# A change to a kernel

A Trainium2 kernel in raw Bass. Each change is traced through the code before it is run; then its result is given, and at the end why.

## The inputs

From the reference program:

~~~python
D_MODEL = 1024
BATCH = 1
SEQ = 512
DEPTH = 2
GRID_W = 64
CTX_LEN = 256
N_EVEN = (DEPTH + 1) // 2
N_ODD = DEPTH // 2
MLA_HEADS = 8
MLA_Q_RANK = 384
MLA_KV_RANK = 256
MLA_NOPE = 64
MLA_ROPE = 32
MLA_V = 64
MLA_QK = MLA_NOPE + MLA_ROPE
GQA_HEADS = 8
GQA_KV_HEADS = 2
GQA_DIM = 64
EVEN_SPLITS = (MLA_Q_RANK, MLA_KV_RANK, MLA_ROPE, GQA_HEADS * GQA_DIM,
               GQA_KV_HEADS * GQA_DIM, GQA_KV_HEADS * GQA_DIM)
EVEN_IN = sum(EVEN_SPLITS)
EVEN_MIX = MLA_HEADS * MLA_V + GQA_HEADS * GQA_DIM
MLSTM_HEADS = 8
MLSTM_QK = 64
MLSTM_V = 128
MLSTM_CONV = 3
MLSTM_CHUNK = 64
ODD_SPLITS = (2 * MLSTM_HEADS * MLSTM_QK, MLSTM_HEADS * MLSTM_V, MLSTM_HEADS * MLSTM_V, 4 * MLSTM_HEADS)
ODD_IN = sum(ODD_SPLITS)
D_FF = 2816
FFN_CONV = 3
Q_BLOCK = 128
ROPE_THETA = 10000.0
EPS = 1e-6
HEAD_DIM = 64
ATTN_HEADS = 8
KV_HEADS = 2
Q_PER_KV = ATTN_HEADS // KV_HEADS
ATTN_WIDTH = ATTN_HEADS * HEAD_DIM
KV_WIDTH = KV_HEADS * HEAD_DIM
WINDOW = 128
BLOCK = 128
def setup_inputs(seed=0):
    out = dict(first_inputs(seed))
    for name, value in second_inputs(seed + 1).items():
        if name != "x":
            out[name + "_2"] = value
    return out
def setup_inputs(seed=0):
    import zlib
    import numpy as np
    out = dict(_drawn_inputs(seed))
    spreads = {}
    factors = {'norm1_g': 4.199,
     'norm2_g': 2.668,
     'ffn_conv_b': 8.0,
     'mla_qa_g': 8.0,
     'mla_w_qb': 2.957,
     'mla_kva_g': 8.0,
     'mla_q_g': 8.0,
     'mla_k_g': 8.0,
     'gqa_q_g': 8.0,
     'gqa_k_g': 8.0,
     'ml_conv_b': 40.434,
     'ml_out_g': 6.998,
     'b_mod_2': 3.332,
     'g_post_2': 8.046,
     'sink_2': 24.367,
     'conv_b_2': 8.0}
    for name, (base, spread) in spreads.items():
        noise = np.random.default_rng([zlib.crc32(name.encode()), seed]).standard_normal(out[name].shape)
        drawn = base * np.exp(spread * noise) if base else spread * noise
        out[name] = __import__('jax').numpy.asarray(drawn.astype(out[name].dtype))
    for name, factor in factors.items():
        out[name] = (out[name] * factor).astype(out[name].dtype)
    return out
~~~

## The kernel

This version passes the check below. Parts that the changes do not touch are left out, as marked.

~~~python
from contextlib import ExitStack
import numpy as np
import concourse.bass as bass
from concourse import mybir
F32 = mybir.dt.float32
F32R = mybir.dt.float32r
ALU = mybir.AluOpType
AF = mybir.ActivationFunctionType
AX = mybir.AxisListType.X
P = 128
D = 1024
KD = D // P
CTX, LAT = 256, 512
TOK = CTX + LAT
HEADS = 8
FF = 2816
FT = FF // P
GROUPS = [(0, 6), (6, 12), (12, 18), (18, 22)]
EPS = 1e-6
MASKED = -1e30
NRING = 4
AHEAD = 2
POOL_LO = (1, 3, 5)
PARAMS = {}
# ... lines 25 to 34 left out
NPARAM = _n
class Job:
    def __init__(self, kind, src, layer, k, cols, row=0, **more):
        self.kind, self.src, self.layer, self.k, self.cols, self.row = kind, src, layer, k, cols, row
        self.m = sum(c[1] for c in cols)
        self.t0 = more.pop("t0", 0)
        self.more = more
        self.n = None
        self.sq = None
def stream(jobs):
    return ("jobs", jobs)
def ada_jobs(src, layer, blk, a, b):
    return [Job("ada", src, layer, 2, [(c * 4 * P, 4 * P)], row=q * 2 * P, blk=blk, group=c, q=q)
            for c in range(a // 4, b // 4) for q in range(KD // 2)]
def mixed(main, extra, per=1):
    out, extra = [], list(extra)
    for j in main:
        out.append(j)
        out += extra[:per]
        extra = extra[per:]
    return out + extra
def ffn_jobs(layer, t0):
    out = []
    for g, (a, b) in enumerate(GROUPS):
        for i in range(a, b):
            out.append(Job("gate", "ffn_w_up", layer, KD, [(i * P, P)], t0=t0, i=i, g=g, at=i - a))
            out.append(Job("val", "ffn_w_up", layer, KD, [(FF + i * P, P)], t0=t0, i=i, g=g, at=i - a))
        for m in range(KD):
            out.append(Job("addx", "ffn_w_down", layer, b - a, [(m * P, P)], row=a * P, t0=t0, col=m,
                           blk=layer, gate=40, rhs="hid", step=("down", layer, g, m)))
    return out
# ... lines 66 to 172 left out
def conv_halves(t0):
    return [(0, LAT)] if t0 else [(0, CTX), (CTX, TOK)]
def segs(t0):
    return [(0, 0, LAT)] if t0 else [(1, 0, CTX), (0, CTX, TOK)]
class Steps:
    def __init__(self):
        self.at, self.known, self.sems = {}, False, {}
    def __call__(self, *key):
        name, value = self.at[key] if self.known else ("dve_done", 0)
        return self.sems[name], value
class Engine:
    def __init__(self, eng, name, steps):
        self.eng, self.name, self.steps = eng, name, steps
        self.count = 0
        self.seen = {}
    def wait_ge(self, sem, value):
        if value > self.seen.get(id(sem), 0):
            self.eng.wait_ge(sem, value)
            self.seen[id(sem)] = value
    def own(self):
        return self.steps.sems[self.name], self.count
    def mark(self, *key):
        self.count += 1
        self.also(*key)
        return self.steps.sems[self.name], 1
    def also(self, *key):
        if key:
            self.steps.at[key] = (self.name, self.count)
def build_program(nc, dram, step):
# ... lines 202 to 205 left out
    def sb(name, shape, off, dt=F32):
        return nc.alloc_sbuf_tensor_at(name, shape, dt, offset=base + int(off * kb))
    X = sb("X", [P, KD, TOK], 0)
    HH = sb("HH", [P, KD, TOK], 24, F32R)
    HL = sb("HL", [P, KD, TOK], 48, F32R)
    RAW = sb("RAW", [P, NRING, KD * P], 72)
    WL = sb("WL", [P, NRING, KD * P], 72, F32R)
    WH = sb("WH", [P, NRING, KD * P], 88, F32R)
    DH = sb("DH", [P, 6, TOK], 104, F32R)
    DL = sb("DL", [P, 6, TOK], 122, F32R)
    T = [sb(f"T{i}", [P, TOK], 173 + 3 * i)[:, :] for i in range(6)]
    TR = sb("TR", [P, 4, LAT], 191)
    rope = {"G": (TR[:, 0, :], TR[:, 1, :]), "M": (TR[0:96, 2, :], TR[0:96, 3, :])}
    CONST = sb("CONST", [P, 7, P], 199)
    IDENT, ONES, BLK64, ROTG, ROTM, GE, LE = (CONST[:, i, :] for i in range(7))
    PAR = sb("PAR", [P, NPARAM], 202.5)
    MOD = sb("MOD", [P, 288], 202.5 + (NPARAM * 4 + 31) // 32 / 32)
    rest = 202.5 + (NPARAM * 4 + 31) // 32 / 32 + 1.125
    AB = sb("AB", [P, 2, KD], rest)
    STAT = sb("STAT", [P, 64], rest + 0.0625)
    CVF = sb("CVF", [P, 2, KD, 2], rest + 0.3125)
    CV4 = sb("CV4", [P, 2, KD, 4], rest + 0.4375, F32R)
    NE = sb("NE", [P, 4, 64], rest + 0.6875)
    assert base + (rest + 1.6875) * kb <= 229344, rest
    EPSC = STAT[:, 60:61]
    AR = [sb(f"AR{i}", [4, 4 * P], (137, 150)[i])[:, :] for i in range(2)]
    CQ = sb("CQ", [P, 3, TOK], 140)
    CKV = sb("CKV", [P, 2, TOK], 149)
    VM = sb("VM", [P, 6, 512], 140)
    GQ = sb("GQ", [P, 4, TOK], 155)
    GK = sb("GK", [P, 1, TOK], 167)
    VG = sb("VG", [P, 6, P], 170)
    MQ = sb("MQ", [96, HEADS, TOK], 24)
    MK = sb("MK", [96, HEADS, TOK], 48)
    OT = sb("OT", [P, 6, D], 104)
    KR = T[5]
    RT_GQ = sb("RT_GQ", [P, LAT], 104)
    RT_MQ = sb("RT_MQ", [P, LAT], 152)
    LH = sb("LH", [P, KD, LAT], 24, F32R)
    LL = sb("LL", [P, KD, LAT], 48, F32R)
    TX = [sb(f"TX{i}", [P, TOK], o)[:, :] for i, o in enumerate((40, 43, 64, 67))]
    LQ = sb("LQ", [P, 4, LAT], 104)
    LK = sb("LK", [P, 4, TOK], 112)
    MV = sb("MV", [P, 6, D], 124)
    OS = sb("OS", [P, KD, LAT], 148)
    GR = sb("GR", [64, 3, TOK], 164)
    SQT = sb("SQT", [P, 4, TOK], 104)
    SK = sb("SK", [P, 1, TOK], 116)
    SV = sb("SV", [P, 6, P], 119)
    GA = sb("GA", [P, 4, TOK], 122)
    UF = sb("UF", [P, 2, TOK], 134)
    SGF = sb("SGF", [P, 2, TOK], 140)
    CV = sb("CV", [P, 2, TOK], 146)
    Y = sb("Y", [P, 2, TOK], 152)
    OS2 = sb("OS2", [P, 6, 512], 158)
    FV = sb("FV", [P, 6, 512], 24)
    FTT = sb("FTT", [P, 2, TOK], 36)
    DFL = sb("DFL", [P, 2, 4, LAT], 48)
    DFC = sb("DFC", [P, 2, 2, CTX], 64)
    DFW = sb("DFW", [P, 4, P], 68)
    YB = sb("YB", [P, KD, TOK], 104)
    ring_of = dict(CQ=CQ, CKV=CKV, GQ=GQ, GK=GK, VG=VG, MQ=MQ, VM=VM, MV=MV, SQT=SQT, SK=SK, SV=SV, GA=GA,
                   UF=UF, SGF=SGF, CV=CV)
    pairs = [ctx.enter_context(nc.psum_tensor(f"pair{i}", [P, D], F32)) for i in range(3)]
    side = [ctx.enter_context(nc.psum_tensor(f"side{i}", [P, LAT], F32)) for i in range(2)]
    def sem(name):
        return ctx.enter_context(nc.semaphore(name))
# ... lines 273 to 284 left out
    def par(name, i=0, p=P):
        c = PARAMS[name] + i
        return PAR[0:p, c:c + 1]
    def par2(name, p=4):
        return PAR[0:p, PARAMS[name]:PARAMS[name] + 2]
    def squares(j):
        return j.kind == "kh" or (j.kind == "qk" and "norm" in j.more)
    def vrow(j):
        return T[j.alt] if j.layer == 0 and j.src in ("att_w_in", "mla_w_kvb") else T[2 + j.alt]
    def modcol(blk):
        return [0, 96, 192, 240][blk]
    def modv(blk, m, s):
        c = modcol(blk) + 2 * m + s
        return MOD[:, c:c + 1]
    def attn_units(which):
        units = []
        def unit(**kw):
            units.append(kw)
        if which == "even":
            for h in range(HEADS):
                for qt in range(6):
                    L = CTX if qt < 2 else TOK
                    unit(q=MQ[:, h, qt * P:qt * P + P], k=[(0, MK[:, h, 0:L])], L=L, v=[VM[:, i, h * 64:h * 64 + 64] for i in range(L // P)],
                         dst=OT[:, qt, h * 64:h * 64 + 64], masks=[], sink=None)
            for h in range(HEADS):
                b = 64 * (h // 4)
                for qt in range(6):
                    L = CTX if qt < 2 else TOK
                    unit(q=GQ[b:b + 64, h % 4, qt * P:qt * P + P], k=[(0, GK[b:b + 64, 0, 0:L])], L=L,
                         v=[VG[:, i, b:b + 64] for i in range(L // P)],
                         dst=OT[:, qt, 512 + h * 64:512 + h * 64 + 64], masks=[], sink=None)
        else:
            l = int(which[3])
            for h in range(HEADS):
                b = 64 * (h // 4)
                for qt in range(0 if l == 0 else 2, 6):
                    masks = []
                    tiles = [0, 1]
                    if qt >= 2:
                        near = [i for i in (qt - 1, qt, qt + 1) if 2 <= i < 6]
                        for n, i in enumerate(near):
                            if i == qt - 1:
                                masks.append((CTX + n * P, GE))
                            if i == qt + 1:
                                masks.append((CTX + n * P, LE))
                        tiles += near
                    ks = [(0, SK[b:b + 64, 0, 0:CTX])]
                    if qt >= 2:
                        ks.append((CTX, SK[b:b + 64, 0, near[0] * P:near[-1] * P + P]))
                    unit(q=SQT[b:b + 64, h % 4, (qt * P - (0 if l == 0 else CTX)):(qt * P - (0 if l == 0 else CTX)) + P], k=ks, L=len(tiles) * P,
                         v=[SV[:, i, b:b + 64] for i in tiles], dst=OS2[:, qt, h * 64:h * 64 + 64],
                         masks=masks, sink=par("sink", l * HEADS + h))
        return units
    def ln_exp(act, dst, src, dim, key):
        n = dst.shape[0]
        act.wait_ge(*act.own())
        nc.scalar.activation(dst, src, AF.Ln, bias=EPSC[0:n, :], scale=1.0 / dim).then_inc(*act.mark(*(key + ("ln",))))
        act.wait_ge(*act.own())
        nc.scalar.activation(dst, dst, AF.Exp, scale=-0.5).then_inc(*act.mark(*(key)))
    def mA(u):
        return (T[0], T[1]) if u % 2 == 0 else (T[2], T[3])
    def mPT(u):
        return (T[4], T[5])[u % 2]
    def mG(d):
        return TX[d]
    def fkey(l):
        return max(j.n for j in jobs if j.kind == "gc" and j.layer == l)
    def mlstm_pe(pe, mm, take, free, uses):
        for i in range(4):
            take(2)
            pe.wait_ge(*step("nrows"))
            for r in range(2):
                ins = nc.tensor.transpose(pairs[2][:, r * 64:r * 64 + 64], GR[0:64, 1 + r, CTX + i * P:CTX + i * P + P], IDENT[0:64, 0:64])
            ins.then_inc(*pe.mark("ncols", i))
            free[2] = [("ncolread", i)]
        pe.wait_ge(*step("psum_read", max(j.n for j in jobs if j.kind == "osig")))
        def scores(u):
            h, j = u // 4, u % 4
            if j == 0:
                for d in range(2):
                    pr = uses[0] % 2
                    uses[0] += 1
                    take(pr)
                    r = 32 * d + h
                    for c in (0, 512):
                        e = min(TOK, c + 512)
                        ins = mm(pairs[pr][:, c:e], IDENT[0:64, r:r + 1].to_broadcast([64, P]), GR[0:64, 0, c:e], start=True, stop=True)
                    ins.then_inc(*pe.mark("g", h, d))
                    free[pr] = [("gread", h, d)]
            pr = uses[0] % 2
            uses[0] += 1
            take(pr)
            b = 64 * (h % 2)
            for c in (0, 512):
                e = min(TOK, c + 512)
                ins = mm(pairs[pr][:, c:e], LQ[b:b + 64, h // 2, j * P:j * P + P], LK[b:b + 64, h // 2, c:e], start=True, stop=True)
            ins.then_inc(*pe.mark("ms", u))
            free[pr] = [("decayed", u)]
        def turn(u):
            h, j = u // 4, u % 4
            take(2)
            pe.wait_ge(*step("diags", u))
            f, b = mA(u)
            for i in range(6):
                c = i * P if i < 3 else 512 + (i - 3) * P
                parts = []
                if i < 2 or i - 2 <= j:
                    parts.append((f, 0))
                if i < 2 or i - 2 >= j:
                    parts.append((b, 1))
                for n, (a, d) in enumerate(parts):
                    ins = mm(pairs[2][:, c:c + P], a[:, i * P:i * P + P], TX[3][:, (2 * (u % 2) + d) * P:(2 * (u % 2) + d + 1) * P],
                             start=n == 0, stop=n == len(parts) - 1)
            ins.then_inc(*pe.mark("mpt", u))
            free[2] = [("mpta", u), ("mptb", u)]
        def pv(u):
            h, j = u // 4, u % 4
            bank = f"side{h % 2}"
            if j == 0:
                take(bank)
            pe.wait_ge(*step("mpta", u))
            pe.wait_ge(*step("mptb", u))
            for i in range(6):
                ins = mm(side[h % 2][:, j * P:j * P + P], MV[:, i, h * P:h * P + P], mPT(u)[:, i * P:i * P + P], start=i == 0, stop=i == 5)
            ins.then_inc(*pe.mark("mpv", u))
            if j == 3:
                free[bank] = [("hnorm", h)]
        def readout(h):
            take(2)
            pe.wait_ge(*step("hsq", h))
            ins = mm(pairs[2][:, 0:LAT], ONES, TX[2][:, 0:LAT], start=True, stop=True)
            ins.then_inc(*pe.mark("hss", h))
            free[2] = [("hrstd", h, "ln")]
        n = 4 * HEADS
        scores(0)
        scores(1)
        turn(0)
        for u in range(n):
            if u + 2 < n:
                scores(u + 2)
            if u + 1 < n:
                turn(u + 1)
            pv(u)
            if u % 4 == 1 and u > 4:
                readout(u // 4 - 1)
        readout(HEADS - 1)
    def prev_val(j, back):
        i, l = j.more["i"] - back, j.layer
        return (l, i) if i >= 0 else ((l - 1, FT + i) if l else (0, 0))
    def mlstm_act(act, A, uses):
        act.wait_ge(*step("gates_ready"))
        for i in range(4):
            act.wait_ge(*step("ncols", i))
            act.wait_ge(*act.own())
            A(TX[2][:, LAT + i * 128 // 2:LAT + i * 64 + 64], pairs[2][:, 0:64], AF.Copy, scale=1.0).then_inc(*act.mark())
            act.wait_ge(*act.own())
            A(T[i][:, 0:64], pairs[2][:, 64:128], AF.Exp).then_inc(*act.mark("ncolread", i))
            act.wait_ge(*act.own())
            A(NE[:, i, :], T[i][:, 0:64], AF.Copy, scale=1.0).then_inc(*act.mark("ne", i))
        def nM(j, d, h):
            c = LAT + j * 64 + 32 * d + h
            return TX[2][:, c:c + 1]
        pr_of = {}
        def plan_uses(u):
            if u % 4 == 0:
                pr_of[("g", u // 4, 0)] = uses[0] % 2
                pr_of[("g", u // 4, 1)] = (uses[0] + 1) % 2
                uses[0] += 2
            pr_of[u] = uses[0] % 2
            uses[0] += 1
        def gcopy(h):
            for d in range(2):
                act.wait_ge(*step("g", h, d))
                if h >= 1:
                    act.wait_ge(*step("dmask", 4 * h - 1))
                act.wait_ge(*act.own())
                A(mG(d), pairs[pr_of[("g", h, d)]][:, 0:TOK], AF.Copy, scale=1.0).then_inc(*act.mark("gread", h, d))
        def decays(u):
            h, j = u // 4, u % 4
            f, b = mA(u)
            if u >= 2:
                act.wait_ge(*step("mpt", u - 2))
            G0, G1 = mG(0), mG(1)
            dg = CTX + P * j
            act.wait_ge(*act.own())
            A(f[:, 0:dg], G0[:, 0:dg], AF.Exp, bias=nM(j, 0, h)).then_inc(*act.mark())
            act.wait_ge(*act.own())
            A(b[:, 0:CTX], G1[:, 0:CTX], AF.Exp, bias=nM(j, 1, h)).then_inc(*act.mark())
            if j < 3:
                act.wait_ge(*act.own())
                A(b[:, dg + P:TOK], G1[:, dg + P:TOK], AF.Exp, bias=nM(j, 1, h)).then_inc(*act.mark())
            act.wait_ge(*step("dmask", u))
            act.wait_ge(*act.own())
            A(f[:, dg:dg + P], f[:, dg:dg + P], AF.Exp, bias=nM(j, 0, h)).then_inc(*act.mark())
            act.wait_ge(*act.own())
            A(b[:, dg:dg + P], b[:, dg:dg + P], AF.Exp, bias=nM(j, 1, h)).then_inc(*act.mark("decay", u))
        def evict(u):
            act.wait_ge(*step("mpt", u))
            if u >= 2:
                act.wait_ge(*step("mpv", u - 2))
            act.wait_ge(*act.own())
            A(mPT(u)[:, 0:3 * P], pairs[2][:, 0:3 * P], AF.Copy, scale=1.0).then_inc(*act.mark("mpta", u))
        def readout(h, part):
            if part == 0:
                act.wait_ge(*step("mpv", 4 * h + 3))
                if h >= 1:
                    act.wait_ge(*step("hfin", h - 1))
                act.wait_ge(*act.own())
                A(TX[2][:, 0:LAT], side[h % 2][:, :], AF.Square).then_inc(*act.mark("hsq", h))
            elif part == 1:
                act.wait_ge(*step("hss", h))
                ln_exp(act, TX[2][:, 0:LAT], pairs[2][:, 0:LAT], P, ("hrstd", h))
            else:
                act.wait_ge(*step("hmul", h))
                act.wait_ge(*act.own())
                nc.scalar.copy(LH[:, h, :], TX[2][:, 0:LAT]).then_inc(*act.mark("hhi", h))
        n = 4 * HEADS
        def prep(u):
            plan_uses(u)
            if u % 4 == 0:
                gcopy(u // 4)
            decays(u)
        prep(0)
        prep(1)
        evict(0)
        for u in range(n):
            if u + 2 < n:
                prep(u + 2)
            if u + 1 < n:
                evict(u + 1)
            if u % 4 == 0 and u >= 4:
                readout(u // 4 - 1, 0)
            if u % 4 == 1 and u >= 4:
                readout(u // 4 - 1, 1)
            if u % 4 == 2 and u >= 4:
                readout(u // 4 - 1, 2)
        for part in range(3):
            readout(HEADS - 1, part)
    def mlstm_dve(dve, V, uses):
        TT, STT, TS = V.tensor_tensor, V.scalar_tensor_tensor, V.tensor_scalar
        dve.wait_ge(*step("softplus"))
        dve.wait_ge(*step("mlsilu", 7))
        F, S2 = T[0][0:64, :], T[1][0:64, :]
        dve.wait_ge(*dve.own())
        STT(F, GR[:, 1, :], 0.0, T[5][0:64, :], ALU.min, ALU.subtract).then_inc(*dve.mark())
        dve.wait_ge(*dve.own())
        V.memset(T[4][0:64, :], 1.0).then_inc(*dve.mark())
        one = T[4]
        dve.wait_ge(*dve.own())
        V.tensor_tensor_scan(S2[0:32, :], one[0:32, :], F[0:32, :], 0.0, ALU.mult, ALU.add).then_inc(*dve.mark())
        dve.wait_ge(*dve.own())
        V.tensor_tensor_scan(S2[32:64, CTX - 1::-1], one[32:64, 0:CTX], F[32:64, CTX - 1::-1], 0.0, ALU.mult, ALU.add).then_inc(*dve.mark())
        dve.wait_ge(*dve.own())
        V.tensor_tensor_scan(S2[32:64, TOK - 1:CTX - 1:-1], one[32:64, 0:LAT], F[32:64, TOK - 1:CTX - 1:-1], S2[32:64, 0:1], ALU.mult, ALU.add).then_inc(*dve.mark())
        G, M = GR[:, 0, :], T[0][0:64, :]
        dve.wait_ge(*dve.own())
        TT(G, G, S2, ALU.subtract).then_inc(*dve.mark())
        dve.wait_ge(*dve.own())
        V.tensor_tensor_scan(M[0:32, :], G[0:32, :], G[0:32, :], 0.0, ALU.max, ALU.max).then_inc(*dve.mark())
        dve.wait_ge(*dve.own())
        V.tensor_tensor_scan(M[32:64, CTX - 1::-1], G[32:64, CTX - 1::-1], G[32:64, CTX - 1::-1], 0.0, ALU.max, ALU.max).then_inc(*dve.mark())
        dve.wait_ge(*dve.own())
        V.tensor_tensor_scan(M[32:64, TOK - 1:CTX - 1:-1], G[32:64, TOK - 1:CTX - 1:-1], G[32:64, TOK - 1:CTX - 1:-1], M[32:64, 0:1], ALU.max, ALU.max).then_inc(*dve.mark())
        dve.wait_ge(*dve.own())
        TS(GR[:, 1, :], M, -1.0, None, ALU.mult).then_inc(*dve.mark())
        dve.wait_ge(*dve.own())
        TT(GR[:, 2, :], GR[:, 1, :], S2, ALU.subtract).then_inc(*dve.mark("nrows"))
        dve.also("gates_ready")
        dve.wait_ge(*step("ne", 3))
        pr_of = {}
        cnt = [uses[0]]
        def plan_uses(u):
            if u % 4 == 0:
                cnt[0] += 2
            pr_of[u] = cnt[0] % 2
            cnt[0] += 1
        def masks(u):
            h, j = u // 4, u % 4
            plan_uses(u)
            f, b = mA(u)
            dg = CTX + P * j
            if j == 0:
                dve.wait_ge(*step("gread", h, 1))
            if u >= 2:
                dve.wait_ge(*step("mpt", u - 2))
            dve.wait_ge(*dve.own())
            TT(f[:, dg:dg + P], mG(0)[:, dg:dg + P], LE, ALU.add).then_inc(*dve.mark())
            dve.wait_ge(*dve.own())
            TT(b[:, dg:dg + P], mG(1)[:, dg:dg + P], GE, ALU.add).then_inc(*dve.mark("dmask", u))
        def weigh(u):
            h, j = u // 4, u % 4
            f, b = mA(u)
            dg = CTX + P * j
            st = 16 * (u % 3)
            S = pairs[pr_of[u]]
            c = [STAT[:, st + i:st + i + 1] for i in range(6)]
            dve.wait_ge(*step("ms", u))
            dve.wait_ge(*step("decay", u))
            ttr = V.tensor_tensor_reduce
            kw = dict(scale=0.125, scalar=0.0, op0=ALU.mult, op1=ALU.add)
            dve.wait_ge(*dve.own())
            ttr(out=f[:, 0:dg + P], in0=f[:, 0:dg + P], in1=S[:, 0:dg + P], accum_out=c[0], **kw).then_inc(*dve.mark())
            dve.wait_ge(*dve.own())
            ttr(out=b[:, 0:CTX], in0=b[:, 0:CTX], in1=S[:, 0:CTX], accum_out=c[1], **kw).then_inc(*dve.mark())
            dve.wait_ge(*dve.own())
            ttr(out=b[:, dg:TOK], in0=b[:, dg:TOK], in1=S[:, dg:TOK], accum_out=c[2], **kw).then_inc(*dve.mark("decayed", u))
            dve.wait_ge(*dve.own())
            TT(c[1], c[1], c[2], ALU.add).then_inc(*dve.mark())
            both, size = STAT[:, st:st + 2], STAT[:, st + 3:st + 5]
            dve.wait_ge(*dve.own())
            STT(size, both, -1.0, both, ALU.mult, ALU.max).then_inc(*dve.mark())
            dve.wait_ge(*dve.own())
            TT(size, size, NE[:, j, h:h + 33:32], ALU.max).then_inc(*dve.mark())
            dve.wait_ge(*dve.own())
            V.reciprocal(STAT[:, st + 5:st + 7], STAT[:, st + 3:st + 5]).then_inc(*dve.mark())
            if u >= 2:
                dve.wait_ge(*step("mpt", u - 2))
            for d in range(2):
                q = (2 * (u % 2) + d) * P
                dve.wait_ge(*dve.own())
                TS(TX[3][:, q:q + P], IDENT, STAT[:, st + 5 + d:st + 6 + d], None, ALU.mult).then_inc(*dve.mark(*(("diags", u) if d else ("diag0", u))))
        def evict(u):
            dve.wait_ge(*step("mpt", u))
            if u >= 2:
                dve.wait_ge(*step("mpv", u - 2))
            dve.wait_ge(*dve.own())
            V.tensor_copy(mPT(u)[:, 3 * P:6 * P], pairs[2][:, 512:512 + 3 * P]).then_inc(*dve.mark("mptb", u))
        def readout(h):
            dve.wait_ge(*step("hrstd", h))
            R = TX[2][:, 0:LAT]
            dve.wait_ge(*dve.own())
            STT(R, side[h % 2][:, :], par("out_g", h), R, ALU.mult, ALU.mult).then_inc(*dve.mark("hnorm", h))
            dve.wait_ge(*dve.own())
            TT(R, R, OS[:, h, :], ALU.mult).then_inc(*dve.mark("hmul", h))
            dve.wait_ge(*step("hhi", h))
            dve.wait_ge(*dve.own())
            TT(LL[:, h, :], R, LH[:, h, :].bitcast(F32), ALU.subtract).then_inc(*dve.mark("hmix", h))
            dve.also("hfin", h)
        n = 4 * HEADS
        masks(0)
        weigh(0)
        masks(1)
        weigh(1)
        evict(0)
        for u in range(n):
            if u + 2 < n:
                masks(u + 2)
                weigh(u + 2)
            if u + 1 < n:
                evict(u + 1)
            if u % 4 == 2 and u >= 4:
                readout(u // 4 - 1)
        readout(HEADS - 1)
        uses[0] = cnt[0]
    @block.tensor
    def _(eng):
        pe = Engine(eng, "pe_done", step)
        free = {}
        uses = [0]
        mm = nc.tensor.matmul
        state = {"hready": [], "first": True}
        def take(bank):
            for key in free.pop(bank, []):
                pe.wait_ge(*step(*key))
        def job(j):
            s = j.n % NRING
            wh, wl = ([t[:, s, k * j.m:(k + 1) * j.m] for k in range(j.k)] for t in (WH, WL))
            if j.kind == "ada":
                q, b = j.more["q"], 0 if j.src == "ada_w" else 1
                if j.n == 0:
                    pe.wait_ge(*step("cvec"))
                if q == 0:
                    take("side1")
                pe.wait_ge(*step("lo", j.n))
                for k in range(j.k):
                    c = CV4[:, b, q * j.k + k, :]
                    mm(side[1][0:4, :], c, wh[k], start=q == 0 and k == 0, stop=False)
                    ins = mm(side[1][0:4, :], c, wl[k], start=False, stop=q == KD // 2 - 1 and k == j.k - 1)
                free["side1"] = [("arow", j.more["blk"], j.more["group"])]
                ins.then_inc(*pe.mark("mm", j.n))
                return
            pr = uses[0] % 2
            uses[0] += 1
            take(pr)
            pe.wait_ge(*step("lo", j.n))
            out = pairs[pr]
            src = j.more.get("rhs", "h")
            lo = j.more.get("lo", 0)
            if src == "hid":
                rh, rl = DH, DL
            elif src == "hl":
                rh, rl = LH, LL
            else:
                rh, rl = HH, HL
            off = 0 if src == "hl" or (src == "hid" and j.t0) else j.t0
            n = TOK - j.t0
            for c in range(0, n, 512):
                e = min(n, c + 512)
                for k in range(j.k):
                    pe_wait_rhs(j, src, k + lo)
                    a, b = rh[:, lo + k, off + c:off + e], rl[:, lo + k, off + c:off + e]
                    mm(out[0:j.m, c:e], wh[k], a, start=k == 0, stop=False)
                    mm(out[0:j.m, c:e], wh[k], b, start=False, stop=False)
                    ins = mm(out[0:j.m, c:e], wl[k], a, start=False, stop=k == j.k - 1)
            ins.then_inc(*pe.mark("mm", j.n))
            free[pr] = [("psum_read", j.n)]
            j.pair = pr
        def pe_wait_rhs(j, src, k):
            if src == "hid" and j.kind == "addx":
                pe.wait_ge(*step("hid", j.layer, j.more["step"][2], k))
            elif src == "hid":
                pe.wait_ge(*step("low", k))
            else:
                for key in state["hready"]:
                    pe.wait_ge(*step(*key, k))
        def sums(sq, ones, n, rows, key, wait):
            take(2)
            pe.wait_ge(*step(*wait))
            for c in range(0, n, 512):
                e = min(n, c + 512)
                ins = mm(pairs[2][0:rows, c:e], ones[0:rows, 0:rows], sq[0:rows, c:e], start=True, stop=True)
            ins.then_inc(*pe.mark(*key))
        for p in phases:
            if p[0] == "cvec":
                pe.wait_ge(consts_loaded, 16 * 4)
            elif p[0] == "jobs":
                js = p[1]
                for stage, j in staged(js):
                    if stage == 0:
                        job(j)
                    if stage == 1:
                        if j.kind == "ada":
                            key = j.more["blk"], j.more["group"]
                            take(2)
                            pe.wait_ge(*step("arow", *key))
                            for f in range(4):
                                ins = mm(pairs[2][:, 2 * f:2 * f + 2], AR[key[0] > 0][:, f * P:f * P + P], par2("sel"), start=True, stop=True)
                            ins.then_inc(*pe.mark("acol", *key))
                            free[2] = [("mod",) + (key[0], 4 * key[1])]
                        if j.kind == "qk" and "norm" in j.more:
                            sums(T[j.alt], BLK64 if j.more["norm"] == "BLK64" else ONES, TOK, j.m, ("ss", j.n), ("sq", j.n))
                            free[2] = [("rstd", j.n, "ln")]
                        if j.kind == "tokmaj":
                            take(2)
                            pe.wait_ge(*step("vrow", j.n))
                            for i in range(6):
                                ins = nc.tensor.transpose(pairs[2][:, i * P:i * P + P], vrow(j)[:, i * P:i * P + P], IDENT)
                            ins.then_inc(*pe.mark("vturn", j.n))
                            free[2] = [("vdone", j.n)]
                        if j.kind == "kh":
                            sums(T[j.alt], ONES, TOK, 96, ("ss", j.n), ("sq", j.n))
                            free[2] = [("rstd", j.n, "ln")]
                    if stage == 2:
                        if (j.kind == "qk") or j.kind == "krope":
                            take("side0")
                            pe.wait_ge(*step("scaled", j.n))
                            b = KR[0:96, :] if j.kind == "krope" else ring_of[j.more["dst"]][0:j.m, j.more["at"], :]
                            lat0 = CTX - j.t0
                            rot = ROTM if j.kind == "krope" or j.more["rope"] == "M" else ROTG
                            ins = mm(side[0][0:j.m, :], rot[0:j.m, 0:j.m], b[:, lat0:lat0 + LAT], start=True, stop=True)
                            ins.then_inc(*pe.mark("rot", j.n))
                            free["side0"] = [("rotread", j.n)]
            elif p[0] == "norm":
                q = p[1]
                n = TOK - q["t0"]
                sums(T[2], ONES, n, P, ("nss", q["id"]), ("nacc", q["id"]))
                free[2] = [("nrstd", q["id"], "ln")]
                state["hready"] = [("hlo", q["id"])]
            elif p[0] == "lownorm":
                for name, sqs in (("cq", 3), ("ckv", 2)):
                    take(2)
                    for k in range(sqs):
                        pe.wait_ge(*step("lsq", name, k))
                        for c in (0, 512):
                            e = min(TOK, c + 512)
                            ins = mm(pairs[2][:, c:e], ONES, T[k][:, c:e], start=k == 0, stop=k == sqs - 1, skip_group_check=True)
                    ins.then_inc(*pe.mark("lss", name))
                    free[2] = [("lrstd", name, "ln")]
            elif p[0] == "attn":
                units = attn_units(p[1])
                w = p[1]
                pe.wait_ge(*step("ready", w))
                pe.wait_ge(*step("ready_act", w))
                def scores(u):
                    x = units[u]
                    pr = uses[0] % 2
                    uses[0] += 1
                    take(pr)
                    out = pairs[pr]
                    pieces = []
                    for c0, k in x["k"]:
                        n = k.shape[-1]
                        edges = {512 - c0} | {e - c0 for m in x["masks"] for e in (m[0], m[0] + P)}
                        cuts = sorted(c for c in edges if 0 < c < n)
                        for a, b in zip([0] + cuts, cuts + [n]):
                            pieces.append((c0 + a, c0 + b, k[:, a:b]))
                    for a, b, k in pieces:
                        ms = [m for m in x["masks"] if a <= m[0] < b]
                        ins = mm(out[:, a:b], x["q"], k, start=True, stop=not ms)
                        for c, mask in ms:
                            ins = mm(out[:, c:c + P], IDENT, mask, start=False, stop=True)
                    ins.then_inc(*pe.mark("s", w, u))
                    free[pr] = [("exp", w, u)]
                def turn(u):
                    x = units[u]
                    nt = x["L"] // P
                    half = nt - nt // 2
                    take(2)
                    pe.wait_ge(*step("exp", w, u))
                    for i in range(nt):
                        c = i * P if i < half else 512 + (i - half) * P
                        ins = nc.tensor.transpose(pairs[2][:, c:c + P], T[u % 2][:, i * P:i * P + P], IDENT)
                    ins.then_inc(*pe.mark("pt", w, u))
                    free[2] = [("pta", w, u), ("ptb", w, u)]
                def pv(u):
                    x = units[u]
                    take(f"side{u % 2}")
                    pe.wait_ge(*step("pta", w, u))
                    pe.wait_ge(*step("ptb", w, u))
                    nt = x["L"] // P
                    for i in range(nt):
                        ins = mm(side[u % 2][:, 0:64], T[2 + u % 2][:, i * P:i * P + P], x["v"][i], start=i == 0, stop=i == nt - 1)
                    ins.then_inc(*pe.mark("pv", w, u))
                    free[f"side{u % 2}"] = [("o", w, u)]
                scores(0)
                scores(1)
                turn(0)
                for u in range(len(units)):
                    if u + 2 < len(units):
                        scores(u + 2)
                    if u + 1 < len(units):
                        turn(u + 1)
                    pv(u)
            elif p[0] == "turn":
                q = p[1]
                src = OT if q["tiles"] == 8 else OS2
                pe.wait_ge(*step("attn_end", q["id"]))
                for qt in range(q["q0"], 6):
                    for half in range(q["tiles"] // 4):
                        pr = uses[0] % 2
                        uses[0] += 1
                        take(pr)
                        for i in range(4):
                            f = half * 4 + i
                            ins = nc.tensor.transpose(pairs[pr][:, i * P:i * P + P], src[:, qt, f * P:f * P + P], IDENT)
                        ins.then_inc(*pe.mark("ot", q["id"], qt, half))
                        free[pr] = [("otread", q["id"], qt, half)]
                state["hready"] = [("hturn", q["id"])] if q["tiles"] == 8 else []
            elif p[0] == "mlstm":
                mlstm_pe(pe, mm, take, free, uses)
                state["hready"] = [("hmix",)]
# ... lines 836 to 886 left out
    def _(eng):
        act = Engine(eng, "act_done", step)
        A = nc.scalar.activation
        nsplit = [0]
        def split():
            if nsplit[0] == len(jobs):
                return
            j = jobs[nsplit[0]]
            nsplit[0] += 1
            act.wait_ge(w_loaded[j.n % NRING], 16 * (j.n // NRING + 1))
            c = j.k * j.m
            act.wait_ge(*act.own())
            nc.scalar.copy(WH[:, j.n % NRING, 0:c], RAW[:, j.n % NRING, 0:c]).then_inc(*act.mark("hi", j.n))
# ... lines 900 to 1004 left out
        def square(q, k):
            n = TOK - q["t0"]
            if k >= 3:
                act.wait_ge(*step("nacc", q["id"], k - 2))
            act.wait_ge(*act.own())
            A(T[k % 2 if k else 2][:, 0:n], X[:, k, q["t0"]:TOK], AF.Square).then_inc(*act.mark("nsq", q["id"], k))
        def mlsilu(i):
            act.wait_ge(*step("mlconv", i))
            if i < 4:
                act.wait_ge(*act.own())
                A(LQ[:, i, :], T[i % 2][:, 0:LAT], AF.Silu).then_inc(*act.mark("mlsilu", i))
            else:
                act.wait_ge(*act.own())
                A(LK[:, i - 4, :], T[i % 2], AF.Silu).then_inc(*act.mark("mlsilu", i))
        act.wait_ge(consts_loaded, 16 * 4)
        uses = [0]
        for pi, p in enumerate(phases):
# ... lines 1022 to 1088 left out
            elif p[0] == "attn":
# ... lines 1090 to 1097 left out
                def exps(u):
# ... lines 1099 to 1109 left out
                    A(T[u % 2][:, 0:x["L"]], pairs[pr][:, 0:x["L"]], AF.Exp, bias=STAT[:, st + 1:st + 2], accum_out=STAT[:, st + 2:st + 3]).then_inc(*act.mark("exp", w, u))
                def evict(u):
                    x = units[u]
                    nt = x["L"] // P
                    half = nt - nt // 2
                    act.wait_ge(*step("pt", w, u))
                    if u >= 2:
                        act.wait_ge(*step("pv", w, u - 2))
                    act.wait_ge(*act.own())
                    A(T[2 + u % 2][:, 0:half * P], pairs[2][:, 0:half * P], AF.Copy, scale=1.0).then_inc(*act.mark("pta", w, u))
                act.wait_ge(*step("attn_free", w))
                exps(0)
                evict(0)
                exps(1)
                for u in range(len(units)):
                    if u + 1 < len(units):
                        evict(u + 1)
                    if u + 2 < len(units):
                        exps(u + 2)
# ... lines 1129 to 1193 left out
    def _(eng):
        dve = Engine(eng, "dve_done", step)
        V = nc.vector
        TT, STT, TS = V.tensor_tensor, V.scalar_tensor_tensor, V.tensor_scalar
        nsplit = [0]
        uses = [0]
        def split():
            if nsplit[0] == len(jobs):
                return
            j = jobs[nsplit[0]]
            nsplit[0] += 1
            dve.wait_ge(*step("hi", j.n))
            c = j.k * j.m
            dve.wait_ge(*dve.own())
            TT(WL[:, j.n % NRING, 0:c], RAW[:, j.n % NRING, 0:c], WH[:, j.n % NRING, 0:c].bitcast(F32), ALU.subtract).then_inc(*dve.mark("lo", j.n))
        def taps(dst, ps, t0, w0, w2, key):
            for a, b in conv_halves(t0):
                dve.wait_ge(*dve.own())
                STT(dst[:, a + 1:b], ps[:, a:b - 1], w0, dst[:, a + 1:b], ALU.mult, ALU.add).then_inc(*dve.mark())
                dve.wait_ge(*dve.own())
                STT(dst[:, a:b - 1], ps[:, a + 1:b], w2, dst[:, a:b - 1], ALU.mult, ALU.add).then_inc(*dve.mark())
            dve.also(*key)
# ... lines 1216 to 1283 left out
        def accumulate(q, k):
            n = TOK - q["t0"]
            dve.wait_ge(*step("nsq", q["id"], k))
            if k:
                dve.wait_ge(*dve.own())
                TT(T[2][:, 0:n], T[2][:, 0:n], T[k % 2][:, 0:n], ALU.add).then_inc(*dve.mark("nacc", q["id"], k))
            if k == KD - 1:
                dve.also("nacc", q["id"])
        def scale_stage(j):
# ... lines 1293 to 1310 left out
            if j.kind == "qk" and "norm" in m:
                dve.wait_ge(*step("rstd", j.n))
                R = T[2 + j.alt]
# ... lines 1314 to 1317 left out
            elif j.kind == "kh":
                dve.wait_ge(*step("rstd", j.n))
                R = T[2 + j.alt]
# ... lines 1321 to 1341 left out
        for pi, p in enumerate(phases):
# ... lines 1343 to 1400 left out
                def lo(k):
                    if k in POOL_LO:
                        return
                    t = (T[0], T[1], T[4], T[5])[k % 4]
                    dve.wait_ge(*step("nhi", q["id"], k))
                    for s, a, b in segs(t0):
                        dve.wait_ge(*dve.own())
                        STT(HL[:, k, t0 + a:t0 + b], t[:, a:b], modv(q["blk"], q["shift"] + k, s), HH[:, k, t0 + a:t0 + b].bitcast(F32), ALU.add, ALU.subtract).then_inc(*dve.mark("hlo", q["id"], k))
# ... lines 1409 to 1431 left out
            elif p[0] == "attn":
# ... lines 1433 to 1435 left out
                def negmax(u):
# ... lines 1437 to 1445 left out
                    else:
                        dve.wait_ge(*dve.own())
                        TS(STAT[:, st + 1:st + 2], STAT[:, st:st + 1], x["sink"], -1.0, ALU.max, ALU.mult).then_inc(*dve.mark("nmax", w, u))
                def evict(u):
                    x = units[u]
                    nt = x["L"] // P
                    half = nt - nt // 2
                    dve.wait_ge(*step("pt", w, u))
                    if u >= 2:
                        dve.wait_ge(*step("pv", w, u - 2))
                    dve.wait_ge(*dve.own())
                    V.tensor_copy(T[2 + u % 2][:, half * P:nt * P], pairs[2][:, 512:512 + (nt - half) * P]).then_inc(*dve.mark("ptb", w, u))
                def out(u):
                    x = units[u]
                    st = 8 * (u % 4)
                    if x["sink"] is not None:
                        dve.wait_ge(*dve.own())
                        TT(STAT[:, st + 2:st + 3], STAT[:, st + 2:st + 3], STAT[:, st + 3:st + 4], ALU.add).then_inc(*dve.mark())
                    dve.wait_ge(*dve.own())
                    V.reciprocal(STAT[:, st + 4:st + 5], STAT[:, st + 2:st + 3]).then_inc(*dve.mark())
                    dve.wait_ge(*step("pv", w, u))
                    dve.wait_ge(*dve.own())
                    TS(x["dst"], side[u % 2][:, 0:64], STAT[:, st + 4:st + 5], None, ALU.mult).then_inc(*dve.mark("o", w, u))
                negmax(0)
                negmax(1)
                evict(0)
                for u in range(len(units)):
                    if u + 2 < len(units):
                        negmax(u + 2)
                    if u + 1 < len(units):
                        evict(u + 1)
                    out(u)
                uses[0] += len(units)
# ... lines 1479 to 1597 left out
def rope_rows(dim, n_freq):
    inv = np.float32(10000.0) ** (-np.arange(n_freq, dtype=np.float32) / np.float32(n_freq))
    t = np.arange(LAT)
    row, col = (t // 64).astype(np.float32), (t % 64).astype(np.float32)
    a = np.concatenate([row[None] * inv[:, None]] * 2 + [col[None] * inv[:, None]] * 2, 0)
    return np.cos(a).astype(np.float32), np.sin(a).astype(np.float32)
def rotation(n, at, block):
    r = np.zeros((P, P), np.float32)
    for s in range(n):
        for half in range(2):
            o = at + s * 4 * block + half * 2 * block
            for i in range(block):
                r[o + block + i, o + i] = -1.0
                r[o + i, o + block + i] = 1.0
    return r
# ... lines 1613 to 1638 left out
def columns(a, p=P):
    a = np.asarray(a)
    return a.reshape(-1, p).T
def lay_out(x):
    consts, rope, dft, chan = shape_constants()
    par = np.zeros((P, NPARAM), np.float32)
    def put(name, a, i=0):
        a = np.asarray(a)
        par[0:a.shape[0], PARAMS[name] + i:PARAMS[name] + i + a.shape[1]] = a
# ... lines 1648 to 1667 left out
    put("sel", np.tile(np.eye(2, dtype=np.float32), (2, 1)))
# ... lines 1669 to 1688 left out
    def tokens(a):
        return np.asarray(a)[0].T.reshape(KD, P, -1).transpose(1, 0, 2)
# ... lines 1691 to 1693 left out
def tensors(nc, arrays):
    dram = {n: nc.dram_tensor(f"in_{n}", a.shape, F32, kind="ExternalInput").ap() for n, a in arrays.items()}
    dram["out"] = nc.dram_tensor("out_x", (D, LAT), F32, kind="ExternalOutput").ap()
    return dram
def kernel(**inputs):
    import concourse.bacc as bacc
    from concourse.bass_utils import run_bass_kernel_spmd
    arrays = lay_out(inputs)
    step = Steps()
    for _ in range(2):
        nc = bacc.Bacc("TRN2", target_bir_lowering=False, num_devices=1)
        build_program(nc, tensors(nc, arrays), step)
    r = run_bass_kernel_spmd(nc, [{f"in_{n}": a for n, a in arrays.items()}], core_ids=[0])
    return np.ascontiguousarray(r.results[0]["out_x"].T)[None]
~~~

## The check

Each version is built for the chip and then run in the instruction-level simulator with its race detector on. The run must end, and the outputs must be finite and agree with the reference within bounds. A version can fail by a data race, a semaphore race, a deadlock, NaN or inf, wrong values, a read of memory that it has not written, or a refusal by the build. The simulator fills memory that was never written with NaN and refuses most reads of bytes that still belong to an earlier tile.

## Change 1, to the kernel above

~~~diff
--- before.py
+++ after.py
@@ -503,15 +503,17 @@
             plan_uses(u)
             if u % 4 == 0:
                 gcopy(u // 4)
+        for u in range(2):
+            prep(u)
             decays(u)
-        prep(0)
-        prep(1)
         evict(0)
         for u in range(n):
             if u + 2 < n:
                 prep(u + 2)
             if u + 1 < n:
                 evict(u + 1)
+            if u + 2 < n:
+                decays(u + 2)
             if u % 4 == 0 and u >= 4:
                 readout(u // 4 - 1, 0)
             if u % 4 == 1 and u >= 4:
@@ -629,9 +631,10 @@
         for u in range(n):
             if u + 2 < n:
                 masks(u + 2)
-                weigh(u + 2)
             if u + 1 < n:
                 evict(u + 1)
+            if u + 2 < n:
+                weigh(u + 2)
             if u % 4 == 2 and u >= 4:
                 readout(u // 4 - 1)
         readout(HEADS - 1)
~~~

### Trace

1. The diff, hunk by hunk.
 - ACT `prep(u)` keeps `plan_uses` and `gcopy`. The start becomes `for u in range(2): prep(u); decays(u)`.
 - In the ACT loop `decays(u + 2)` moves behind `evict(u + 1)`. It touches T[0..3], reads TX[0], TX[1] and nM in TX[2], waits on `mpt` and `dmask`, and marks `decay`.
 - In the DVE loop `weigh(u + 2)` moves behind `evict(u + 1)`. It touches pairs[0/1], T[0..3], STAT and TX[3], and marks `decayed` and `diags`.

2. The start. ACT issues prep(0), decays(0), prep(1), decays(1), evict(0), exactly as before. DVE still issues masks(0), weigh(0), masks(1), weigh(1), evict(0). Each unit from 2 to 31 gets one decays and one weigh, in trips 0 to 29. Trips 30 and 31 add none, and evict(31) is in trip 30.

3. Trip 0: is there a cycle? PE issues scores(2), whose bank waits for `decayed` 0, already in the DVE prefix. Then turn(1) needs `diags` 1 and `mpta`/`mptb` 0, also in the prefixes. ACT evict(1) and DVE evict(1) need only `mpt` 1. ACT decays(2) then needs `mpt` 0 and `dmask` 2; DVE masks(2) stands before its evict. DVE weigh(2) needs `ms` 2 and `decay` 2. Every edge points backwards.

4. Trip 2, where a head begins. A head makes six bank uses: g0 on pair 0, g1 on pair 1, then ms on 0, 1, 0, 1. PE scores(4) needs `decayed` 2 and `decayed` 3, from DVE trips 0 and 1. Decay 3 comes from ACT trip 1, after evict(2), and `mpt` 2 is PE trip 1, before scores(4). The ms product for unit 4 needs `gread` (1,0). ACT gcopy(1) still precedes evict(3) and needs only `g` and `dmask` 3 (DVE trip 1). PE can therefore reach turn(3), on which both evictions wait.

5. Does gcopy now overwrite G before its readers finish? gcopy(h) is in trip 4h-2; decays(4h-1) is in trip 4h-3 and earlier on ACT, with `act.wait_ge(*act.own())` before the write. The DVE reader is covered by `step("dmask", 4 * h - 1)`. For h=1 that is unit 3 in trip 1 and the copy in trip 2. The new G is also not needed by an old decay.

6. Trips 5 and 6, the readout. In trip 5 PE does scores(7), turn(6), pv(5), readout(0); its take(2) needs both evictions of 6. Those no longer stand behind decays(7) and weigh(7). ACT decays(7) needs `dmask` 7, issued before DVE evict(6), and then part 1 can meet `hss` 0. In trip 6 turn(7) needs `diags` 7 (DVE trip 5) and the `ln` mark. DVE weigh(8) meets decay 8, which ACT issues before part 2 waits for `hmul` 0; DVE reaches readout(0) after weigh(8) and publishes `hmul` before it waits for `hhi`. That order does not close a loop.

7. Factor buffers. Units u and u+2 share mA. decays(u+2) and masks(u+2) each wait for `mpt` u, and weigh(u) finished earlier for turn(u) to run. With u=2, dg=512: ACT writes f[0:512], b[0:256] and b[640:768], while DVE masks writes columns 512:640. These are disjoint, and the diagonal exponentials wait for `dmask`. weigh waits for `decay`. The longer gap between masks and weigh contains only evict, which writes T[4] or T[5] columns 384:768.

8. PSUM. The Trainium skill's PSUM page makes two engines on one bank and quadrant at once an error, reads included. ACT evicts pairs[2] columns 0:384 and DVE columns 512:896, which are separate 2 KiB banks. weigh's reads of pair 0/1 end in `decayed` before PE rewrites the pair, and ACT's G copy ends in `gread` before ms lands there. DVE and ACT never share a pair at the same time.

9. Other slots. mPT(u+1) is guarded by `mpv` u-1 in both evictions. TX[3] halves are guarded by `mpt` u; STAT bases 0, 16, 32 reach column 38 and miss EPSC at 60. pr_of is still filled by masks before weigh and by prep before the copies.

10. Semaphores. Each engine increments its own semaphore by 1 after waiting for its own count, and both passes of the build emit the new order, so the values in `steps.at` follow the move. Every wait travelled with its function.

11. The riskiest new placement is decays and weigh behind evictions that depend on PE. It is held acyclic by turn(u+1) needing only `diags` u+1 from the previous trip. G reuse is closed by `dmask` 4h-1. No arithmetic changes, so a pass is forecast.

Verdict before the run: it passes the check (chance of passing: 95 in 100).

### Result

The version passed the check.

## Why change 1 passed

A near version deadlocked:

~~~text
DeadlockException: Deadlock detected!
simulate(): machine quiescent with 40 timeline(s) still parked — deadlock:
  Core 0: PE waits for ACT, ACT waits for PE.
  Core 0: PE is stuck at I-7980 (Matmult, kernel.py:380): act_done (Sem101) is 758 and must be >= 760. ACT I-16758 (Activation, kernel.py:486) would add 1, but comes 1 instruction after I-16757, where ACT is stuck; 878 more instructions would add to it.
  Core 0: AC
~~~

From that version to this one:

~~~diff
--- before.py
+++ after.py
@@ -504,13 +504,15 @@
             if u % 4 == 0:
                 gcopy(u // 4)
+        for u in range(2):
+            prep(u)
             decays(u)
-        prep(0)
-        prep(1)
         evict(0)
         for u in range(n):
+            if u + 2 < n:
+                prep(u + 2)
             if u + 1 < n:
                 evict(u + 1)
             if u + 2 < n:
-                prep(u + 2)
+                decays(u + 2)
             if u % 4 == 0 and u >= 4:
                 readout(u // 4 - 1, 0)
~~~

The fragile place is the start of a head. In trip u = 4h-2 the tensor engine issues `scores(u + 2)` before `turn(u + 1)`. The third product there, `ms` of unit 4h, reuses the PSUM pair of the first G broadcast, so its `take(pr)` waits for `gread` (h, 0), marked in `gcopy(h)`. ScalarE's `evict(u + 1)` waits for `mpt` 4h-1, which `turn(4h-1)` marks only afterwards. ScalarE must therefore run `gcopy(h)` before that evict. The passing version keeps `prep(u + 2)`, with `gcopy`, first and moves only `decays(u + 2)` behind it. No tensor-engine wait ahead of `turn(u + 1)` needs that decay.

The near version put the whole `prep(u + 2)`, `gcopy` included, behind `evict(u + 1)`. Its message shows PE and ACT waiting on each other: PE at a matmul needs `act_done` 760 and finds 758, and ACT is parked one instruction before the increment that would make 759. That fits the evict's own mark as 759 and `gread` as 760. The message names no head; head 1, trip 2, is likely. DVE's `weigh(u + 2)` may follow its evict, because `scores(u + 2)` needs `decayed` only from units u and u+1. The rule comes from the code: each engine issues in order, and a mark that PE needs before `turn` must precede the wait on that turn.

On a chip. No chip run of this version is shown, and a pass in the simulator leaves that open.

The trace in hindsight. The forecast was right. Step 4 decided it: `gcopy(1)` "still precedes evict(3)", so PE can reach `turn(3)`; the near version breaks just that order. Three statements are false. Step 10, "Each engine increments its own semaphore by 1 after waiting for its own count": ScalarE and VectorE do so here, but the tensor engine's marks in `mlstm_pe` have no `pe.wait_ge(*pe.own())` before them. Step 8, "DVE and ACT never share a pair at the same time": both evictions read `pairs[2]` after the same `mpt`; what keeps them apart is the banks, columns 0:384 against 512:896. Step 11, "turn(u+1) needing only `diags` u+1": `take(2)` also needs `mpta` and `mptb` of u, and after a readout the `hrstd` `ln` mark. Step 11 also puts the main risk on decays and weigh and leaves out the place of `gcopy`. Step 4's pair numbers assume an even use count on entry, which is not printed; the alternation holds either way. The pass settles the doubts about cycles in steps 3, 4 and 6 for the simulator.

To carry over. When work is moved behind an eviction that waits for a tensor-engine turn, list every mark the tensor engine needs before it issues that turn, including those needed only at the start of a head, and check that each is still issued ahead of the eviction.
